# TensorE filler matmuls ahead of the expert phase, and a split, reordered first expert pair

A Trainium2 kernel in raw Bass, reviewed for correctness before it was run.

## The reference

~~~python
import math
import jax, jax.numpy as jnp
from jax import lax
import numpy as np
D_MODEL = 1024
BATCH = 1
SEQ = 512
DEPTH = 1
HEAD_DIM = 64
MIX_WIDTH = D_MODEL
DIFF_VDIM = 2 * HEAD_DIM
DIFF_HEADS = (MIX_WIDTH // 2) // DIFF_VDIM
SB_HEADS = (MIX_WIDTH // 2) // HEAD_DIM
DIFF_QK = DIFF_HEADS * 2 * HEAD_DIM
DIFF_V = DIFF_HEADS * DIFF_VDIM
SB_W = SB_HEADS * HEAD_DIM
IN_COLS = 2 * DIFF_QK + DIFF_V + 3 * SB_W
Q_BLOCK = 128
N_GROUPS = 4
EXPERTS_PER_GROUP = 8
TOP_K_IN_GROUP = 2
D_EXPERT = 256
N_MOD = 6
EPS = 1e-6
kernel_name = "hymba_diff_stickbreak_hmoe_block"
def rms_norm(x, g):
    xf = x.astype(jnp.float32)
    y = xf * lax.rsqrt(jnp.mean(xf * xf, axis=-1, keepdims=True) + EPS)
    return (y * g.astype(jnp.float32)).astype(x.dtype)
def modulate(h, shift, scale):
    return h * (1.0 + scale[:, None, :]) + shift[:, None, :]
def alibi_slopes(n_heads):
    return 2.0 ** (-8.0 * jnp.arange(1, n_heads + 1, dtype=jnp.float32) / n_heads)
def diff_attention(q, k, v, lam):
    B, H, _, S, d = q.shape
    nb = S // Q_BLOCK
    slopes = alibi_slopes(H)
    spos = jnp.arange(S)
    qb = q.reshape(B, H, 2, nb, Q_BLOCK, d).transpose(3, 0, 1, 2, 4, 5)
    def one_block(args):
        q_blk, i = args
        tpos = i * Q_BLOCK + jnp.arange(Q_BLOCK)
        dist = tpos[:, None] - spos[None, :]
        s = jnp.einsum('bhmqd,bhmkd->bhmqk', q_blk, k).astype(jnp.float32)
        bias = -slopes[:, None, None, None] * dist.astype(jnp.float32)
        s = jnp.where(dist >= 0, s + bias, -jnp.inf)
        p = jax.nn.softmax(s, axis=-1)
        a = p[:, :, 0] - lam * p[:, :, 1]
        return jnp.einsum('bhqk,bhkd->bhqd', a.astype(v.dtype), v)
    out = lax.map(one_block, (qb, jnp.arange(nb)))
    return out.transpose(1, 0, 3, 2, 4).reshape(B, S, H, v.shape[-1])
def stick_breaking_attention(q, k, v):
    B, H, S, d = q.shape
    nb = S // Q_BLOCK
    scale = 1.0 / math.sqrt(d)
    spos = jnp.arange(S)
    qb = q.reshape(B, H, nb, Q_BLOCK, d).transpose(2, 0, 1, 3, 4)
    def one_block(args):
        q_blk, i = args
        tpos = i * Q_BLOCK + jnp.arange(Q_BLOCK)
        mask = spos[None, :] < tpos[:, None]
        z = jnp.einsum('bhqd,bhkd->bhqk', q_blk, k).astype(jnp.float32) * scale
        log_beta = jax.nn.log_sigmoid(z)
        log_rem = jnp.where(mask, jax.nn.log_sigmoid(-z), 0.0)
        suffix = lax.cumsum(log_rem, axis=3, reverse=True) - log_rem
        a = jnp.where(mask, jnp.exp(log_beta + suffix), 0.0)
        return jnp.einsum('bhqk,bhkd->bhqd', a.astype(v.dtype), v)
    out = lax.map(one_block, (qb, jnp.arange(nb)))
    return out.transpose(1, 0, 3, 2, 4).reshape(B, S, H, d)
def hier_moe(h, w_group, b_group, w_erouter, b_expert, w1, w3, w2):
    B, S, D = h.shape
    ht = h.reshape(B * S, D)
    g_logits = (ht @ w_group + b_group).astype(jnp.float32)
    p_group = jax.nn.softmax(g_logits, axis=-1)
    _, g_sel = lax.top_k(g_logits, 1)
    gate_group = jnp.take_along_axis(p_group, g_sel, axis=-1)
    g_sel = g_sel[:, 0]
    e_all = (jnp.einsum('td,gde->tge', ht, w_erouter) + b_expert).astype(jnp.float32)
    e_logits = jnp.take_along_axis(e_all, g_sel[:, None, None], axis=1)[:, 0]
    top_vals, top_idx = lax.top_k(e_logits, TOP_K_IN_GROUP)
    top_w = jax.nn.softmax(top_vals, axis=-1)
    within = jnp.sum(jax.nn.one_hot(top_idx, EXPERTS_PER_GROUP, dtype=jnp.float32)
                     * top_w[..., None], axis=1)
    combine = (gate_group[:, :, None]
               * jax.nn.one_hot(g_sel, N_GROUPS, dtype=jnp.float32)[:, :, None]
               * within[:, None, :]).astype(ht.dtype)
    out = jnp.zeros_like(ht)
    for g in range(N_GROUPS):
        hg = jax.nn.silu(jnp.einsum('td,edf->tef', ht, w1[g])) * jnp.einsum('td,edf->tef', ht, w3[g])
        out = out + jnp.einsum('tef,efd->td', hg * combine[:, g, :, None], w2[g])
    return out.reshape(B, S, D)
def setup_inputs(seed: int = 0) -> dict:
    key = jax.random.key(seed)
    ks = jax.random.split(key, 24)
    f32 = jnp.float32
    L, D, d = DEPTH, D_MODEL, HEAD_DIM
    G, E, F = N_GROUPS, EXPERTS_PER_GROUP, D_EXPERT
    nrm = lambda k, shape, s: jax.random.normal(k, shape, f32) * s
    return {
        "x": nrm(ks[0], (BATCH, SEQ, D), 1.0),
        "c": nrm(ks[1], (BATCH, D), 1.0),
        "w_ada": nrm(ks[2], (L, D, N_MOD * D), 0.5 * D ** -0.5),
        "b_ada": nrm(ks[3], (L, N_MOD * D), 0.02),
        "g_attn": 1.0 + nrm(ks[4], (L, D), 0.05),
        "w_in": nrm(ks[5], (L, D, IN_COLS), D ** -0.5),
        "q_norm_g": 1.0 + nrm(ks[6], (L, d), 0.05),
        "k_norm_g": 1.0 + nrm(ks[7], (L, d), 0.05),
        "lambda_q1": nrm(ks[8], (L, d), 0.1),
        "lambda_k1": nrm(ks[9], (L, d), 0.1),
        "lambda_q2": nrm(ks[10], (L, d), 0.1),
        "lambda_k2": nrm(ks[11], (L, d), 0.1),
        "diff_out_g": 1.0 + nrm(ks[12], (L, DIFF_VDIM), 0.05),
        "sb_out_g": 1.0 + nrm(ks[13], (L, d), 0.05),
        "w_out": nrm(ks[14], (L, MIX_WIDTH, D), MIX_WIDTH ** -0.5),
        "g_ffn": 1.0 + nrm(ks[15], (L, D), 0.05),
        "w_group": nrm(ks[16], (L, D, G), D ** -0.5),
        "b_group": nrm(ks[17], (L, G), 0.01),
        "w_erouter": nrm(ks[18], (L, G, D, E), D ** -0.5),
        "b_expert": nrm(ks[19], (L, G, E), 0.01),
        "w1": nrm(ks[20], (L, G, E, D, F), D ** -0.5),
        "w3": nrm(ks[21], (L, G, E, D, F), D ** -0.5),
        "w2": nrm(ks[22], (L, G, E, F, D), F ** -0.5),
    }
def reference(x, c, w_ada, b_ada, g_attn, w_in, q_norm_g, k_norm_g,
              lambda_q1, lambda_k1, lambda_q2, lambda_k2, diff_out_g, sb_out_g,
              w_out, g_ffn, w_group, b_group, w_erouter, b_expert, w1, w3, w2):
    B, S, D = x.shape
    d = HEAD_DIM
    qk_scale = 1.0 / math.sqrt(d)
    for layer in range(DEPTH):
        lambda_init = 0.8 - 0.6 * math.exp(-0.3 * layer)
        mod = jax.nn.silu(c) @ w_ada[layer] + b_ada[layer]
        sh_a, sc_a, gt_a, sh_f, sc_f, gt_f = jnp.split(mod, N_MOD, axis=-1)
        h = modulate(rms_norm(x, g_attn[layer]), sh_a, sc_a)
        proj = h @ w_in[layer]
        cuts = np.cumsum([DIFF_QK, DIFF_QK, DIFF_V, SB_W, SB_W])
        dq, dk, dv, sq, sk, sv = jnp.split(proj, cuts.tolist(), axis=-1)
        dq = dq.reshape(B, S, DIFF_HEADS, 2, d).transpose(0, 2, 3, 1, 4)
        dk = dk.reshape(B, S, DIFF_HEADS, 2, d).transpose(0, 2, 3, 1, 4)
        dq = rms_norm(dq, q_norm_g[layer]) * qk_scale
        dk = rms_norm(dk, k_norm_g[layer])
        dv = dv.reshape(B, S, DIFF_HEADS, DIFF_VDIM).transpose(0, 2, 1, 3)
        lam = (jnp.exp(jnp.sum(lambda_q1[layer] * lambda_k1[layer]).astype(jnp.float32))
               - jnp.exp(jnp.sum(lambda_q2[layer] * lambda_k2[layer]).astype(jnp.float32))
               + lambda_init)
        a_out = diff_attention(dq, dk, dv, lam)
        a_out = rms_norm(a_out, diff_out_g[layer]) * (1.0 - lambda_init)
        a_out = a_out.reshape(B, S, DIFF_V)
        sq = sq.reshape(B, S, SB_HEADS, d).transpose(0, 2, 1, 3)
        sk = sk.reshape(B, S, SB_HEADS, d).transpose(0, 2, 1, 3)
        sv = sv.reshape(B, S, SB_HEADS, d).transpose(0, 2, 1, 3)
        b_out = stick_breaking_attention(sq, sk, sv)
        b_out = rms_norm(b_out, sb_out_g[layer]).reshape(B, S, SB_W)
        y = jnp.concatenate([a_out, b_out], axis=-1) @ w_out[layer]
        x = x + gt_a[:, None, :] * y
        h = modulate(rms_norm(x, g_ffn[layer]), sh_f, sc_f)
        y = hier_moe(h, w_group[layer], b_group[layer], w_erouter[layer], b_expert[layer],
                     w1[layer], w3[layer], w2[layer])
        x = x + gt_f[:, None, :] * y
    return x
_drawn_inputs = setup_inputs
def setup_inputs(seed=0):
    import zlib
    import numpy as np
    out = dict(_drawn_inputs(seed))
    spreads = {}
    factors = {'g_attn': 3.439,
     'q_norm_g': 6.832,
     'k_norm_g': 7.317,
     'lambda_q1': 4.368,
     'lambda_k1': 8.0,
     'lambda_q2': 8.0,
     'diff_out_g': 5.338,
     'sb_out_g': 4.548,
     'g_ffn': 3.164,
     'b_group': 8.0,
     'b_expert': 8.0}
    for name, (base, spread) in spreads.items():
        noise = np.random.default_rng([zlib.crc32(name.encode()), seed]).standard_normal(out[name].shape)
        drawn = base * np.exp(spread * noise) if base else spread * noise
        out[name] = __import__('jax').numpy.asarray(drawn.astype(out[name].dtype))
    for name, factor in factors.items():
        out[name] = (out[name] * factor).astype(out[name].dtype)
    return out
~~~

## The kernel before

This version passed the check below.

Parts that the change does not touch are left out, as marked.

~~~python
from contextlib import ExitStack
import concourse.bass as bass
from concourse import mybir
F32 = mybir.dt.float32
F32R = mybir.dt.float32r
BF16 = mybir.dt.bfloat16
F16 = mybir.dt.float16
I32 = mybir.dt.int32
ALU = mybir.AluOpType
ACT = mybir.ActivationFunctionType
X = mybir.AxisListType.X
P = 128
T = 512
D = 1024
NT = T // P
KD = D // P
HD = 64
DH = 4
SH = 8
G = 4
EG = 8
E = G * EG
F = 256
FC = F // P
NR = G + G * EG
C = 64
MAXOV = 2 * T // (C + 1)
NQ = E // 2
NQOV = (MAXOV + 1) // 2
NCOL = NQ + NQOV
R = 3
SKIP = 60000
EPS = 1e-6
LAMBDA_INIT = 0.2
ZOFF = {0: 0, 1: 512, 3: 896, 2: 1024}
ZCOLS = 1280
ZPARTS = (slice(512, ZCOLS), slice(0, 512))
COLLECT_BANK = (0, 1, 4, 5, 2, 3, 6, 7)
XT_BANK = (2, 3, 4, 5, 6, 7, 1, 2)
def plan_jobs():
    head = [("qk", n) for n in range(8)] + [("v", t, 0) for t in range(NT)] + [("gate", 0, 0), ("gate", 0, 1)]
    steps = {s: [] for s in range(20)}
    halves = [(job, part) for job in [("sq", n) for n in range(4)] + [("sk", n) for n in range(4)]
              + [("v", n, 1) for n in range(NT)] for part in range(2)]
    for s in range(16):
        for _ in range({8: 0, 15: 2}.get(s, 2 if s < 8 else 1)):
            steps[s].append(halves.pop(0))
    steps[3].append((("col", 2), None))
    steps[8] += [(("col", 3), None), (("shift_router",), None)]
    steps[12].append((("gate", 1, 0), None))
    steps[14].append((("gate", 1, 1), None))
    ended = {s: [job for job, part in steps[s] if part != 0] for s in range(20)}
    order = head + [job for s in range(20) for job in ended[s]]
    return head, steps, ended, {j: n for n, j in enumerate(order)}
SHIFT_A, SCALE_A, GATE_A, SHIFT_F, SCALE_F, GATE_F = range(6)
ADA_STEPS = (0, 2, 4, 6, 8, 9, 10, 11)
DIFF_STEPS, STICK_0 = NT * DH + 2, NT * DH
STEPS = STICK_0 + SH + 5
def fin_step(f):
    return 4 * f + 5
def plan_transposes():
    order = []
    for s in range(STEPS):
        if 1 <= s <= NT * DH:
            order.append(("unit", s - 1))
        order += [("fin", f) for f in range(DH) if s == fin_step(f) + 2]
    return order, {w: n for n, w in enumerate(order)}
def plan_releases(job_no):
    freed, count = {}, [0, 0]
    for job, n in sorted(job_no.items(), key=lambda kv: kv[1]):
        if job[0] == "qk":
            freed[job] = ("qk", job[1] + 1)
            continue
        count[n % 2] += 1
        freed[job] = (n % 2, count[n % 2])
    return freed
def hymba_block(nc, x, c, w_ada, b_ada, g_attn, w_in, q_norm_g, k_norm_g, lambda_q1, lambda_k1,
                lambda_q2, lambda_k2, diff_out_g, sb_out_g, w_out, g_ffn, w_group, b_group,
                w_erouter, b_expert, w1, w3, w2, out):
    head_jobs, step_parts, step_jobs, job_no = plan_jobs()
    job_at = {n: job for job, n in job_no.items()}
    T_order, T_no = plan_transposes()
    freed = plan_releases(job_no)
    xn_dram = nc.dram_tensor("xn_rows", (T, D), F32, kind="Internal").ap()
    y_dram = nc.dram_tensor("pair_rows", (2 * T, D), F32, kind="Internal").ap()
    with ExitStack() as ctx:
        def sb(name, shape, dt=F32):
            return ctx.enter_context(nc.sbuf_tensor(name, shape, dt))
        placed = {}
        def placed_sb(name, shape):
            placed[name] = (nc.sbuf_base + 31) // 32 * 32
            return sb(name, shape)
        def rounded(name, shape, over, column=0):
            return nc.alloc_sbuf_tensor_at(name, shape, F32R, offset=placed[over] + 4 * column)
        def sem(name):
            return ctx.enter_context(nc.semaphore(name))
# ... lines 97 to 111 left out
        tri_bf = sb("tri_bf", [P, P], BF16)
        ones_bf = sb("ones_bf", [P, P], BF16)
        tables = sb("tables", [P, 2, NCOL], I32)
        ints = sb("ints", [P, 96], I32)
# ... lines 116 to 140 left out
        rows = work[:, 4096:6144].rearrange("p (r k) -> p r k", r=2)
        heT = work[:, 0:2048].rearrange("p (r k) -> p r k", r=2)
        ysb = work[:, 2048:4096].rearrange("p (r k) -> p r k", r=2)
        slot_iota, slot_int = work[:, 6144:6144 + P], work[:, 6400:6400 + P].bitcast(I32)
        gact, ge_act = work[:, 6144:6144 + F], work[:, 6144 + F:6144 + 2 * F]
        rt = work[:, 6656:8192]
        geT = rt[:, 0:FC * P]
        spread = rt[:, 256:256 + T].rearrange("p (t s) -> p t s", t=NT)
        collect = rt[:, 256 + T:256 + 2 * T].rearrange("p (t k) -> p t k", t=NT)
        place_w = rt[:, 1424:1432]
        nought = val[:, 0, 512:1024]
        hT_f = hT[:].rearrange("p a b -> p (a b)")
# ... lines 153 to 162 left out
        ]
        w1s = [s[0].rearrange("p (k f) -> p k f", k=KD) for s in slots]
        w3s = [s[1].rearrange("p (k f) -> p k f", k=KD) for s in slots]
        w2s = [s[2].rearrange("p (f n) -> p f n", f=FC) for s in slots]
        ramp = work[:, 1280:1792].bitcast(I32)
        lam_in = work[:, 1024:1280].rearrange("p (v d) -> p v d", v=4)
        masks = rt[:, 1200:1392].bitcast(BF16).rearrange("p (k t e) -> p k t e", k=3, t=NT)
        exp_g = rt[:, 1400:1416]
        exp_d = rt[:, 1416:1420]
        def fin_pair(t):
            n = t * 2048
            return stage[:].rearrange("p a b -> p (a b)")[:, n:n + 2048].rearrange("p (k n) -> p k n", k=2)
        at = [0]
        def cols(n):
            at[0] += n
            return small[:, at[0] - n:at[0]]
        c_col, cs = cols(8), cols(8)
        b_col = cols(32).rearrange("p (v k) -> p v k", v=4)
# ... lines 181 to 195 left out
        banks = ctx.enter_context(nc.psum_tensor("banks", [P, 8, 512], F32))
# ... lines 197 to 232 left out
        plan_ready = sem("plan_ready")
        w1_in, w3_in, w2_in = ([sem(f"w{k}_in{n}") for n in range(R)] for k in (1, 3, 2))
        rows_in = [sem("rows_in0"), sem("rows_in1")]
        rows_zero = sem("rows_zero")
        h1_done = sem("h1_done")
        first_half = sem("first_half")
        eT_done, he_mul, heT_ready, h_done, silu_ready, ge_ready, geT_done, geT_ready, ye_done, ysb_ready = (
            sem(n) for n in ("eT_done", "he_mul", "heT_ready", "h_done", "silu_ready", "ge_ready", "geT_done",
                             "geT_ready", "ye_done", "ysb_ready"))
        y_stored = [sem("y_stored0"), sem("y_stored1")]
        pairs_in = [sem(f"pairs_in{n}") for n in range(NT)]
        fin_a, fin_b, fin_p, fin_c, out_stored = (sem(n) for n in ("fin_a", "fin_b", "fin_p", "fin_c", "out_stored"))
        zero_ready, zero_stored = sem("zero_ready"), sem("zero_stored")
        spread_ready, spread_T, collect_ready = sem("spread_ready"), sem("spread_T"), sem("collect_ready")
        y_last, ysb_last, collected = sem("y_last"), sem("ysb_last"), sem("collected")
        eps_ready, consts_dve, lam_exp = sem("eps_ready"), sem("consts_dve"), sem("lam_exp")
# ... lines 249 to 259 left out
        def piece(n):
            w = stage[:, n % 2, :].rearrange("p (k n) -> p k n", k=KD if n < 6 else 4)
            return w, piece_in[n % 2], 16 * (n // 2 + 1)
        def quarter(v, i):
            n = 4 * (v - 2) + i
            w = stage[:, 2, (n % 2) * 2048:(n % 2 + 1) * 2048].rearrange("p (k n) -> p k n", k=2)
            return n, w, quarter_in[n % 2], 16 * (n // 2 + 1)
        shift_w = [val_f.rearrange("p (k n) -> p k n", k=4),
                   qk_f[:, 4096:8192].rearrange("p (k n) -> p k n", k=4)]
        scale_w = [stage[:, 2, :].rearrange("p (k n) -> p k n", k=4),
                   stage[:, 1, :].rearrange("p (k n) -> p k n", k=4)]
        def row(v):
            return v.rearrange("l n -> (l n)").partition_broadcast(P)
        wr_raw = wrA[:].rearrange("p k r -> p (k r)")
        params = [
# ... lines 275 to 291 left out
        N_PARAMS = len(params)
        def chunk_hi(n):
            return w_hi_spare[:] if n in (12, 16) else w_hi[:, :, (n % 4) * P:(n % 4 + 1) * P]
        def split_chunk(n):
            raw, arrived, value = piece(n // 4)
            lo = w_lo_parts[:, (n // 4) % 2, :].rearrange("p (k n) -> p k n", k=KD)
            if n < 2:
                arrived = early_in
            part = slice((n % 4) * P, (n % 4 + 1) * P)
            return raw[:, :, part], chunk_hi(n), lo[:, :, part], arrived, value
        def split_at(s):
            return {0: (13,), 6: (19, 20), 7: (21, 22), 8: (23,)}.get(s, (s + 13,) if s < 6 else ())
        IN_JOBS = ([("qk", n) for n in range(8)] + [("v", t, 0) for t in range(NT)] + [("sq", n) for n in range(4)]
                   + [("sk", n) for n in range(4)] + [("v", t, 1) for t in range(NT)])
        def chunk_job(n):
            return IN_JOBS[n // 4 * 4 + 3] if IN_JOBS[n][0] == "v" else IN_JOBS[n]
        def hi_before(n):
            return {12: None, 16: 12, 20: 8}.get(n, n - 4 if n >= 4 else None)
        IN_LAST = {0: ("qk", 3), 1: ("qk", 7), 2: ("v", 3, 0), 3: ("sq", 3), 4: ("sk", 3), 5: ("v", 3, 1)}
        block = ctx.enter_context(nc.Block())
        @block.sync
        def _(sp):
# ... lines 314 to 325 left out
            for n in range(8):
                if n == 0:
                    dst, arrived, _ = piece(0)
                    sp.dma_start(dst[:, :, 0:2 * P], in_v[:, :, 0:2 * P]).then_inc(early_in, 16)
                    sp.dma_start(dst[:, :, 2 * P:4 * P], in_v[:, :, 2 * P:4 * P]).then_inc(arrived, 16)
                    continue
                if n == 1:
# ... lines 333 to 335 left out
                if n >= 2:
                    sp.wait_ge(job_done, job_no[IN_LAST[n - 2]] + 1)
                dst, arrived, _ = piece(n)
                src = in_v[:, :, n * 512:(n + 1) * 512] if n < 6 else out_v[:, 4 * (n - 6):4 * (n - 6) + 4, :]
                sp.dma_start(dst, src).then_inc(arrived, 16)
                if n == 4:
                    sp.wait_ge(zero_ready, 1)
                    sp.dma_start(y_dram.rearrange("(p a) (h c) -> p (a h) c", p=P, c=512),
                                 nought.unsqueeze(1).to_broadcast([P, 16, 512])).then_inc(zero_stored, 16)
            def load_expert(e, s):
                sp.dma_start(slots[s][0], w1_v[e]).then_inc(w1_in[s // 2], 16)
                sp.dma_start(slots[s][1], w3_v[e]).then_inc(w3_in[s // 2], 16)
                sp.dma_start(w2_dst[s], w2_v[e]).then_inc(w2_in[s // 2], 16)
            def load_pair(e0, e1, place, up_free, down_free):
                sp.wait_ge(h1_done, up_free)
                sp.dma_start(slots[2 * place][0], w1_v[e0]).then_inc(w1_in[place], 16)
                sp.dma_start(slots[2 * place + 1][0], w1_v[e1]).then_inc(w1_in[place], 16)
                sp.wait_ge(h_done, up_free)
                sp.dma_start(slots[2 * place][1], w3_v[e0]).then_inc(w3_in[place], 16)
                sp.dma_start(slots[2 * place + 1][1], w3_v[e1]).then_inc(w3_in[place], 16)
                sp.wait_ge(ye_done, down_free)
                sp.dma_start(w2_dst[2 * place], w2_v[e0]).then_inc(w2_in[place], 16)
                sp.dma_start(w2_dst[2 * place + 1], w2_v[e1]).then_inc(w2_in[place], 16)
            sp.wait_ge(job_done, job_no[("v", 3, 1)] + 1)
            sp.dma_start(xr[:], x_rows).then_inc(x_again, 16)
# ... lines 361 to 364 left out
            load_expert(2, 2)
            sp.dma_start(slots[5][0], w1_v[5]).then_inc(w1_in[2], 16)
            sp.dma_start(w2_dst[5], w2_v[5]).then_inc(w2_in[2], 16)
            sp.wait_ge(y_done, 2 * NT)
# ... lines 369 to 371 left out
            sp.wait_ge(xn_stored, 16 * NT)
            sp.dma_start(slots[5][1], w3_v[5]).then_inc(w3_in[2], 16)
            with sp.Fori(0, NQ // R - 1) as it:
                for n in range(R):
# ... lines 376 to 397 left out
        def _(pool):
# ... lines 399 to 434 left out
            for v in range(GATE_A, GATE_F + 1):
                for i in range(4):
                    n, dst, arrived, _ = quarter(v, i)
                    if n == 0:
                        pool.wait_ge(scale_used, KD // 2)
# ... lines 440 to 451 left out
                    if n >= 2:
                        pool.wait_ge(ada_used, n - 1)
                    g.dma_start(dst, ada_v[:, 2 * i:2 * i + 2, v * D:(v + 1) * D]).then_inc(arrived, 16)
                for u, vec in enumerate((GATE_A, GATE_F)):
                    if v == vec:
# ... lines 457 to 502 left out
        def _(act):
# ... lines 504 to 522 left out
            def w_round(n):
                raw, hi, _, arrived, value = split_chunk(n)
                act.wait_ge(arrived, value)
                if hi_before(n) is not None:
                    act.wait_ge(job_done, job_no[chunk_job(hi_before(n))] + 1)
# ... lines 528 to 684 left out
            def gate_pair(n):
                act.wait_ge(h_done, n)
                a.activation(gact, banks[:, 2, 0:F], ACT.Silu).then_inc(silu_ready, 1)
                act.wait_ge(geT_done, n)
# ... lines 689 to 702 left out
        def _(dve):
# ... lines 704 to 721 left out
            v.memset(ones, 1.0).then_inc(consts_dve, 1)
            v.memset(ones_bf[:], 1.0).then_inc(consts_dve, 1)
            v.memset(zero32, 0.0).then_inc(consts_dve, 1)
            link(v.memset(halves, 0.0))
# ... lines 726 to 730 left out
            def ada_quarter(vec, i):
# ... lines 732 to 737 left out
                n, src, arrived, value = quarter(vec, i)
                dve.wait_ge(arrived, value)
                link(accumulate(acc[:, vec % 2, :], src[:, 0, :], 2 * i, i == 0))
                accumulate(acc[:, vec % 2, :], src[:, 1, :], 2 * i + 1, False).then_inc(ada_used, 1)
# ... lines 742 to 813 left out
            def max_unit(u):
# ... lines 815 to 818 left out
                W = (i + 1) * P
# ... lines 820 to 827 left out
            def combine_unit(u):
                i = u % NT
                W = (i + 1) * P
# ... lines 831 to 1004 left out
            v.tensor_tensor(onehot, slot_iota.unsqueeze(1).to_broadcast([P, 2 * NT, P]),
                            lof.unsqueeze(2).to_broadcast([P, 2 * NT, P]), ALU.is_equal)
            hot_col = rt[:, 0:NT * NCOL].bitcast(F16).rearrange("p (c q) -> p c q", c=2 * NT)
            link(v.tensor_tensor(hot_col, slot_iota[:, 0:NCOL].unsqueeze(1).to_broadcast([P, 2 * NT, NCOL]),
                                 hif.unsqueeze(2).to_broadcast([P, 2 * NT, NCOL]), ALU.is_equal))
# ... lines 1010 to 1020 left out
            dve.wait_ge(table_ready, 1)
            over = rt[0:1, 0:2 * NQOV * E].rearrange("p (b e) -> p b e", e=E)
            nover = sel[0:1, 0, 0:2 * NQOV]
            link(v.tensor_tensor(over, incl[0:1, :].unsqueeze(1).to_broadcast([1, 2 * NQOV, E]),
# ... lines 1025 to 1038 left out
            def modulate(n, r):
                dve.wait_ge(eT_done, n)
                dst = heT[:, r, :].rearrange("p (k t) -> p k t", k=KD)
                src = banks[:, 0:2, :].rearrange("p b (k t) -> p (b k) t", t=P)
                v.tensor_tensor(dst, src, mod[:, 3, :].unsqueeze(2).to_broadcast([P, KD, P]), ALU.mult).then_inc(he_mul, 1)
                dve.wait_ge(he_mul, n)
                v.tensor_tensor(dst, dst, mod[:, 2, :].unsqueeze(2).to_broadcast([P, KD, P]), ALU.add).then_inc(heT_ready, 1)
            def gated(n):
                dve.wait_ge(silu_ready, n)
# ... lines 1048 to 1052 left out
            def modulate_first():
                dve.wait_ge(eT_done, 1)
                half = KD // 2
                dst = heT[:, 0, 0:half * P].rearrange("p (k t) -> p k t", k=half)
                src = banks[:, 0, :].rearrange("p (k t) -> p k t", t=P)
                v.tensor_tensor(dst, src, mod[:, 3, 0:half].unsqueeze(2).to_broadcast([P, half, P]), ALU.mult).then_inc(he_mul, 1)
                dve.wait_ge(he_mul, 1)
                v.tensor_tensor(dst, dst, mod[:, 2, 0:half].unsqueeze(2).to_broadcast([P, half, P]), ALU.add).then_inc(heT_ready, 1)
            dve.wait_ge(fT_done, NT)
            dve.wait_ge(xn_stored, 16 * NT)
# ... lines 1063 to 1080 left out
            dve.wait_ge(spread_T, 1)
            v.tensor_copy(collect.rearrange("p t k -> p (t k)"), banks[:, 6, :]).then_inc(collect_ready, 1)
            pair(1, 1, None)
            pair(2, 0, 16)
# ... lines 1085 to 1102 left out
            dve.wait_ge(y_stored[1], 16 * (NQ // 2 - 1))
            for half in range(2):
                dve.wait_ge(y_last, half + 1)
                part = slice(half * 512, half * 512 + 512)
                v.tensor_tensor(ysb[:, 1, part], banks[:, 6 + half, :], gates[:, 1, part], ALU.mult).then_inc(ysb_last, 1)
            first_choice(2)
            first_choice(3)
# ... lines 1110 to 1115 left out
        def _(pe):
# ... lines 1117 to 1119 left out
            def x_T(t, k):
                return nc.tensor.transpose(banks[:, XT_BANK[k], t * P:(t + 1) * P],
                                           xn[:, t, :].rearrange("p (j k) -> p k j", k=KD)[:, k, :], ident)
            def column_sums(v, used):
                pe.wait_ge(used, KD)
                for k in range(KD):
                    ins = mm(banks[:, 0, 8 * v + k:8 * v + k + 1],
                             acc[:, v, :].rearrange("p (j k) -> p k j", k=KD)[:, k, :], ones[:, 0:1],
                             start=(v + k == 0), stop=True, skip_group_check=True)
                return ins
            for t in range(NT):
                if t == NT - 1:
# ... lines 1132 to 1142 left out
            def wait_freed(job):
                which, value = freed[job]
                pe.wait_ge(qk_raw if which == "qk" else bank_free[which], value)
            def run(job, part=None):
                ks = range(KD) if part is None else range(part * KD // 2, (part + 1) * KD // 2)
                n = job_no[job]
                bank = banks[:, n % 2, :]
# ... lines 1150 to 1154 left out
                elif kind == "gate":
                    v = 2 if job[1] == 0 else 5
                    pe.wait_ge(ada_used, 4 * (v - 1))
                    ins = mm(bank, ones, acc[:, v % 2, job[2] * 512:job[2] * 512 + 512], start=True, stop=True)
                elif kind == "col":
                    v = job[1] + 1
                    pe.wait_ge(ada_used, 4 * (v - 1))
                    for k in range(KD):
                        ins = mm(bank[:, k:k + 1], acc[:, v % 2, :].rearrange("p (j k) -> p k j", k=KD)[:, k, :],
                                 ones[:, 0:1], start=(k == 0), stop=True, skip_group_check=True)
                elif kind == "shift_router":
                    wait_freed(("col", 2))
# ... lines 1167 to 1171 left out
            def qk_norm(n):
                pe.wait_ge(sq_ready, n + 1)
                if n >= 2:
                    pe.wait_ge(rqk_ready, n - 1)
                mm(banks[:, 2 + n % 2, :], halves, sqb[:, n % 2, :], start=True, stop=True).then_inc(norm_done, 1)
            def project(job, bank, ks):
                c = IN_JOBS.index(job)
                lo = w_lo_parts[:, c // 4 % 2, :].rearrange("p (k n) -> p k n", k=KD)
                if job[0] == "v":
                    pe.wait_ge(w_split, c // 4 * 4 + 4)
                    part = slice(job[1] * P, (job[1] + 1) * P)
                    for k in ks:
                        mm(bank, hT_hi[:, k, part], w_hi[:, k, :], start=(k == 0), stop=False)
                        mm(bank, hT_hi[:, k, part], lo[:, k, :], start=False, stop=False)
                        ins = mm(bank, hT_lo[:, k, part], w_hi[:, k, :], start=False, stop=(k == KD - 1))
                    return ins
                part = slice((c % 4) * P, (c % 4 + 1) * P)
                pe.wait_ge(w_split, c + 1)
                hi = chunk_hi(c)
                for k in ks:
                    mm(bank, hi[:, k, :], hT_hi[:, k, :], start=(k == 0), stop=False)
                    mm(bank, hi[:, k, :], hT_lo[:, k, :], start=False, stop=False)
                    ins = mm(bank, lo[:, k, part], hT_hi[:, k, :], start=False, stop=(k == KD - 1))
                return ins
            def first_pair():
                lo = w_lo_parts[:, 0, :].rearrange("p (k n) -> p k n", k=KD)
                for c in range(2):
                    part = slice(c * P, (c + 1) * P)
                    pe.wait_ge(w_split, c + 1)
                    for k in range(KD):
                        pe.wait_ge(hT_hi_ready, k + 1 if c == 0 else KD)
                        mm(banks[:, c, :], w_hi[:, k, part], hT_hi[:, k, :], start=(k == 0), stop=False)
                        mm(banks[:, c, :], lo[:, k, part], hT_hi[:, k, :], start=False, stop=False)
                for c in range(2):
                    for k in range(KD):
                        if k < 6:
                            pe.wait_ge(hT_lo_dve, k + 1)
                        else:
                            pe.wait_ge(hT_lo_pool, k - 5)
                        ins = mm(banks[:, c, :], w_hi[:, k, c * P:(c + 1) * P], hT_lo[:, k, :], start=False,
# ... lines 1212 to 1220 left out
            def scores(u):
                h, i = u // NT, u % NT
                W = (i + 1) * P
# ... lines 1224 to 1228 left out
                for m in range(2):
                    q = qkT[m * HD:(m + 1) * HD, h, i * P:(i + 1) * P]
                    k = qkT[m * HD:(m + 1) * HD, 4 + h, 0:W]
                    ins = mm(banks[:, 2 + 2 * (u % 2) + m, 0:W], q, k, start=True, stop=True)
                ins.then_inc(score_done, 1)
            def T_free(n):
                if n >= 1:
                    kind, w = T_order[n - 1]
                    pe.wait_ge(probT_ready if kind == "unit" else mix_ready, w + 1)
            def probT_make(u):
                i = u % NT
# ... lines 1240 to 1244 left out
            def pv(u):
# ... lines 1246 to 1252 left out
                for kb in range(i + 1):
                    ins = mm(banks[:, 7, i * P:(i + 1) * P], probT[:, u % 2, kb * P:(kb + 1) * P],
                             val[:, kb, h * P:(h + 1) * P], start=(i == 0 and kb == 0), stop=(kb == i),
                             skip_group_check=True)
                ins.then_inc(pv_done, 1)
            def fin_T(f):
# ... lines 1259 to 1264 left out
            def stick_scores(n):
# ... lines 1266 to 1272 left out
                for i, blocks in enumerate(((1, 3, 2), (0,))):
                    if n >= 2:
                        pe.wait_ge(stick_raw, 2 * n - 3 + i)
                    for kb in blocks:
                        W = T - kb * P
                        k = qkT[s * HD:(s + 1) * HD, 12 + pair, kb * P:(kb + 1) * P]
                        q = qkT[s * HD:(s + 1) * HD, 8 + pair, kb * P:T]
                        mm(zps[n % 2][:, ZOFF[kb]:ZOFF[kb] + W], k, q, start=(kb != 3), stop=True, skip_group_check=True)
                    for kb in blocks:
                        ins = mm(zps[n % 2][:, ZOFF[kb]:ZOFF[kb] + P], ident_bf, later_bf, start=False, stop=True,
                                 skip_group_check=True)
                    ins.then_inc(z_done, 1)
            def stick_sums(n):
                for part, ready in ((soft_hi, soft_hi_ready), (soft_lo, soft_ready)):
                    for i, blocks in enumerate(((3, 2, 1), (0,))):
                        pe.wait_ge(ready, 2 * n + 1 + i)
                        for kb in blocks:
                            for j in range(kb, NT):
                                W = T - j * P
                                o = ZOFF[kb] + (j - kb) * P
                                still = negtri if j == kb else negones
                                ins = mm(zps[n % 2][:, o:o + W], still[:], part[:, n % 2, ZOFF[j]:ZOFF[j] + W],
                                         start=False, stop=True, skip_group_check=True)
                        if part is soft_lo:
                            ins.then_inc(tri_done, 1)
            def stick_pv(p):
                pe.wait_ge(stick_raw, 4 * p + 4)
                if p == 0:
                    pe.wait_ge(o_copied, DH)
                else:
                    pe.wait_ge(pair_mix, p)
                for kb in range(NT):
                    W = T - kb * P
                    for s in range(2):
                        n = 2 * p + s
                        ins = mm(banks[s * HD:(s + 1) * HD, 7, kb * P:T], val[:, kb, 512 + n * HD:512 + (n + 1) * HD],
                                 stick[n % 3][:, ZOFF[kb]:ZOFF[kb] + W], start=(kb == 0), stop=(kb == NT - 1),
                                 skip_group_check=True)
                ins.then_inc(spv_done, 1)
            def stick_norm(p):
                pe.wait_ge(pair_sq, p + 1)
                if p == 0:
                    pe.wait_ge(mix_ready, DH)
                else:
                    pe.wait_ge(pair_rstd, p)
                mm(banks[:, 6, :], halves, obuf[:, p % 2, :], start=True, stop=True).then_inc(pair_sums, 1)
            def out_proj(w, ks=range(KD)):
                t, half = w // 2, w % 2
                if ks[0] == 0:
                    if w == 0:
                        for n in (6, 7):
                            _, arrived, value = piece(n)
                            pe.wait_ge(arrived, value)
                    if w <= 2:
                        pe.wait_ge(stick_raw, 2 * (SH - 1))
                    elif w <= 4:
                        pe.wait_ge(stick_raw, 2 * SH)
                    else:
                        pe.wait_ge(y_scaled, w - 4)
                if ks[-1] >= DH:
                    pe.wait_ge(pair_mix, ks[-1] - DH + 1)
                for k in ks:
                    wv = piece(6 + k // 4)[0]
                    ins = mm(banks[:, w % 5, :], mixT[:, k, t * P:(t + 1) * P],
                             wv[:, k % 4, half * 512:(half + 1) * 512], start=(k == 0), stop=(k == KD - 1))
                if ks[-1] == KD - 1:
                    ins.then_inc(y_done, 1)
# ... lines 1340 to 1377 left out
            def logits(t):
                if t == 0:
                    pe.wait_ge(wrA_ready, 1)
                pe.wait_ge(x2T_ready, t + 1)
                if t == 0:
                    mm(banks[:, 5, NT * NR:(NT + 1) * NR], ones[0:1, :], router_row[0:1, 1, :], start=True, stop=True,
                       skip_group_check=True)
                for k in range(KD):
                    ins = mm(banks[:, 5, t * NR:(t + 1) * NR], x2T[:, t % 2, k * P:(k + 1) * P], wrA[:, k, :],
                             start=False, stop=(k == KD - 1), skip_group_check=True)
                ins.then_inc(logits_done, 1)
            out_proj(3, range(7))
            for w in range(4):
                out_proj(w, range(7, 8))
            out_proj(4)
            for t in range(NT - 1):
                rows_T(t)
                if t >= 1:
                    logits(t - 1)
                out_proj(t + 5)
            logits(NT - 2)
            rows_T(NT - 1)
            logits(NT - 1)
            pe.wait_ge(masks_ready, 1)
            for t in range(NT):
                for j in range(t + 1):
                    mm(banks[:, 0, t * E:(t + 1) * E], tri_bf[:] if j == t else ones_bf[:], masks[:, 2, j, :],
                       start=(t == 0), stop=(j == t), skip_group_check=True)
            for j in range(NT):
                ins = mm(banks[:, 0, NT * E:NT * E + E], ones_bf[:], masks[:, 2, j, :], start=False, stop=(j == NT - 1),
                         skip_group_check=True)
            ins.then_inc(rank_done, 1)
            pe.wait_ge(onehot_ready, 1)
            for n in range(2 * NT):
                ins = mm(banks[:, 1, 0:NCOL], onehot[:, n, :], rt[:, 0:NT * NCOL].bitcast(F16)[:, n * NCOL:(n + 1) * NCOL],
                         start=(n == 0), stop=(n == 2 * NT - 1))
            ins.then_inc(table_done, 1)
            def expert_T(n, arrived, r):
                pe.wait_ge(arrived[0], arrived[1])
                if n is not None:
                    pe.wait_ge(he_mul, n)
                for k in range(KD):
                    ins = nc.tensor.transpose(banks[:, k // 4, (k % 4) * P:(k % 4 + 1) * P],
                                              rows[:, r, k * P:(k + 1) * P], ident)
                ins.then_inc(eT_done, 1)
            def expert_h(n, place, value, r):
                for up, arrived, ws in ((0, w1_in, w1s), (1, w3_in, w3s)):
                    pe.wait_ge(arrived[place], value)
                    for k in range(KD):
                        for half in range(2):
                            ins = mm(banks[half * C:(half + 1) * C, 2, up * F:(up + 1) * F],
                                     heT[:, r, k * P + half * C:k * P + (half + 1) * C], ws[2 * place + half][:, k, :],
                                     start=(up + k == 0), stop=(k == KD - 1), skip_group_check=True)
                    ins.then_inc(h_done if up else h1_done, 1)
            def expert_geT(n):
                pe.wait_ge(ge_ready, n)
                for fc in range(FC):
                    ins = nc.tensor.transpose(banks[:, 3, fc * P:(fc + 1) * P], ge_act[:, fc * P:(fc + 1) * P], ident)
                ins.then_inc(geT_done, 1)
            def y_half(col, place, r):
                for fc in range(FC):
                    for half in range(2):
                        ins = mm(banks[half * C:(half + 1) * C, 4 + 2 * r + col, :],
                                 geT[:, fc * P + half * C:fc * P + (half + 1) * C],
                                 w2s[2 * place + half][:, fc, col * 512:(col + 1) * 512],
                                 start=(fc == 0), stop=(fc == FC - 1))
                return ins
            def expert_y(n, n_free, place, value, r):
                pe.wait_ge(geT_ready, n)
                pe.wait_ge(w2_in[place], value)
                if n_free is not None:
                    pe.wait_ge(ysb_ready, n_free)
                y_half(0, place, r)
                y_half(1, place, r).then_inc(ye_done, 1)
            def pair(q, r, place, value, y_free, next_rows):
                expert_T(q + 1, next_rows, 1 - r)
                pe.wait_ge(heT_ready, q + 1)
                expert_h(q + 1, place, value, r)
                expert_geT(q + 1)
                expert_y(q + 1, q - 1 if y_free else None, place, value, r)
            def spread_turn():
                pe.wait_ge(spread_ready, 1)
                for t in range(NT):
                    ins = nc.tensor.transpose(banks[:, 6, t * P:(t + 1) * P], spread[:, t, :], ident)
                ins.then_inc(spread_T, 1)
            def turn(q, more=0):
                return more + 32 * (q // R + 1)
            def rows_of(q, more=0):
                return rows_in[q % 2], more + 16 * (q // 2 + 1)
            expert_T(None, rows_of(0), 0)
            pe.wait_ge(first_half, 1)
            for q in range(3):
                if q == 1:
                    spread_turn()
                    pe.wait_ge(collect_ready, 1)
                pair(q, q % 2, q % R, turn(q), q >= 2, rows_of(q + 1))
            with pe.Fori(0, (NQ - 4) // 6) as it:
                for q in range(3, 9):
                    pair(it * 6 + q, q % 2, q % R, turn(q, it * 64), True, rows_of(q + 1, it * 48))
            pe.wait_ge(plan_ready, 1)
            nq = pe.value_load(plan[0:1, 2 * NQOV:2 * NQOV + 1], min_val=0, max_val=NQOV)
            with pe.If(nq > 0):
                with pe.Fori(0, nq) as m:
                    place, value = 1, m * 32 + 32 * ((NQ + 1) // R + 1)
                    expert_T(m + NQ, (rows_in[0], m * 16 + 16 * (NQ // 2 + 1)), 0)
                    pe.wait_ge(heT_ready, m + (NQ + 1))
                    expert_h(m + NQ, place, value, 0)
                    expert_geT(m + NQ)
                    expert_y(m + NQ, m + (NQ - 1), place, value, 0)
            place, value = (NQ - 1) % R, turn(NQ - 1)
            pe.wait_ge(heT_ready, NQ)
            expert_h(nq + NQ, place, value, 1)
            expert_geT(nq + NQ)
            pe.wait_ge(geT_ready, nq + NQ)
            pe.wait_ge(w2_in[place], value)
            pe.wait_ge(ysb_ready, NQ - 2)
            for col in range(2):
                y_half(col, place, 1).then_inc(y_last, 1)
            pe.wait_ge(silu_ready, nq + NQ)
            for n in range(2 * NT):
                half, t = n // NT, n % NT
                if t == 0:
                    pe.wait_ge(ysb_last, half + 1)
                mm(banks[:, COLLECT_BANK[n], :], collect[:, t, :], ysb[:, 1, half * 512:half * 512 + 512],
                   start=True, stop=True).then_inc(collected, 1)
_INS = ["x", "c", "w_ada", "b_ada", "g_attn", "w_in", "q_norm_g", "k_norm_g", "lambda_q1", "lambda_k1",
        "lambda_q2", "lambda_k2", "diff_out_g", "sb_out_g", "w_out", "g_ffn", "w_group", "b_group",
        "w_erouter", "b_expert", "w1", "w3", "w2"]
def kernel(**inputs):
    import numpy as _np
    import concourse.bacc as _bacc
    from concourse import mybir as _mybir
    from concourse.bass_utils import run_bass_kernel_spmd as _run
    nc = _bacc.Bacc("TRN2", target_bir_lowering=False, num_devices=1)
    arrays, args = {}, []
    for name in _INS:
        a = _np.ascontiguousarray(inputs[name])
        arrays[f"in_{name}_dram"] = a
        args.append(nc.dram_tensor(f"in_{name}_dram", a.shape, _mybir.dt.from_np(a.dtype), kind="ExternalInput").ap())
    args.append(nc.dram_tensor("out_0_dram", (1, T, D), _mybir.dt.float32, kind="ExternalOutput").ap())
    hymba_block(nc, *args)
    r = _run(nc, [arrays], core_ids=[0])
    return r.results[0]["out_0_dram"]
~~~

## The change

The change keeps TensorE busy while the routing tables are finished and the first gathered rows arrive, so that the expert matmuls start at the full array clock. It issues `FILLERS` throwaway matmuls into bank 7, which no one needs yet. It also splits `expert_h` into `expert_up` calls, so that the first pair can run its w1 half before it waits for the second pair's rows and transposes them.

~~~diff
--- before.py
+++ after.py
@@ -35,8 +35,9 @@
 ZOFF = {0: 0, 1: 512, 3: 896, 2: 1024}
 ZCOLS = 1280
 ZPARTS = (slice(512, ZCOLS), slice(0, 512))
 COLLECT_BANK = (0, 1, 4, 5, 2, 3, 6, 7)
+FILLERS = 14
 XT_BANK = (2, 3, 4, 5, 6, 7, 1, 2)
 def plan_jobs():
     head = [("qk", n) for n in range(8)] + [("v", t, 0) for t in range(NT)] + [("gate", 0, 0), ("gate", 0, 1)]
     steps = {s: [] for s in range(20)}
@@ -1419,17 +1420,19 @@
                 for k in range(KD):
                     ins = nc.tensor.transpose(banks[:, k // 4, (k % 4) * P:(k % 4 + 1) * P],
                                               rows[:, r, k * P:(k + 1) * P], ident)
                 ins.then_inc(eT_done, 1)
+            def expert_up(arrived, ws, up, place, value, r):
+                pe.wait_ge(arrived[place], value)
+                for k in range(KD):
+                    for half in range(2):
+                        ins = mm(banks[half * C:(half + 1) * C, 2, up * F:(up + 1) * F],
+                                 heT[:, r, k * P + half * C:k * P + (half + 1) * C], ws[2 * place + half][:, k, :],
+                                 start=(up + k == 0), stop=(k == KD - 1), skip_group_check=True)
+                return ins
             def expert_h(n, place, value, r):
-                for up, arrived, ws in ((0, w1_in, w1s), (1, w3_in, w3s)):
-                    pe.wait_ge(arrived[place], value)
-                    for k in range(KD):
-                        for half in range(2):
-                            ins = mm(banks[half * C:(half + 1) * C, 2, up * F:(up + 1) * F],
-                                     heT[:, r, k * P + half * C:k * P + (half + 1) * C], ws[2 * place + half][:, k, :],
-                                     start=(up + k == 0), stop=(k == KD - 1), skip_group_check=True)
-                    ins.then_inc(h_done if up else h1_done, 1)
+                expert_up(w1_in, w1s, 0, place, value, r).then_inc(h1_done, 1)
+                expert_up(w3_in, w3s, 1, place, value, r).then_inc(h_done, 1)
             def expert_geT(n):
                 pe.wait_ge(ge_ready, n)
                 for fc in range(FC):
                     ins = nc.tensor.transpose(banks[:, 3, fc * P:(fc + 1) * P], ge_act[:, fc * P:(fc + 1) * P], ident)
@@ -1463,14 +1466,21 @@
             def turn(q, more=0):
                 return more + 32 * (q // R + 1)
             def rows_of(q, more=0):
                 return rows_in[q % 2], more + 16 * (q // 2 + 1)
+            for n in range(FILLERS):
+                mm(banks[:, 7, :], ones_bf[:], rt[:, 0:256].bitcast(BF16), start=True, stop=True)
             expert_T(None, rows_of(0), 0)
             pe.wait_ge(first_half, 1)
-            for q in range(3):
-                if q == 1:
-                    spread_turn()
-                    pe.wait_ge(collect_ready, 1)
+            pe.wait_ge(heT_ready, 1)
+            expert_up(w1_in, w1s, 0, 0, turn(0), 0).then_inc(h1_done, 1)
+            expert_T(1, rows_of(1), 1)
+            expert_up(w3_in, w3s, 1, 0, turn(0), 0).then_inc(h_done, 1)
+            expert_geT(1)
+            expert_y(1, None, 0, turn(0), 0)
+            spread_turn()
+            pe.wait_ge(collect_ready, 1)
+            for q in range(1, 3):
                 pair(q, q % 2, q % R, turn(q), q >= 2, rows_of(q + 1))
             with pe.Fori(0, (NQ - 4) // 6) as it:
                 for q in range(3, 9):
                     pair(it * 6 + q, q % 2, q % R, turn(q, it * 64), True, rows_of(q + 1, it * 48))
~~~

## The check

The check is the build for the chip, then a run in the instruction-level simulator with its race detector on. The run must end, and the outputs must be finite and agree with the reference within bounds. The ways it can end:

A. it passes
B. a data race: two accesses to the same memory (SBUF, PSUM or DRAM) that nothing orders, a PSUM bank conflict among them
C. a semaphore race: a wait that different increments can meet, or an increment or clear that is not ordered with a wait and can change what the wait sees
D. deadlock or hang: instructions wait on each other for ever, whether the build finds the cycle, the simulator stops, or the run times out
E. NaN or inf turns up in an output or on the way
F. wrong values: finite, but they differ from the reference by more than the check allows
G. a read of memory that was never written or still holds another tile's data, or an access out of bounds
H. the build refuses the kernel: no space, an operand or instruction that the hardware rules do not allow, or a check of the builder such as low-precision accumulation
I. the chip stops the program with an error

## The review, before the run

**Reordered first pair.**
- The w1 half of pair 0 reads all of `heT[:, 0]`. It runs after `pe.wait_ge(first_half, 1)` and `pe.wait_ge(heT_ready, 1)`, the same two waits that preceded it before. Safe.
- `expert_T(1, rows_of(1), 1)` overwrites banks 0 and 1. It still waits for `he_mul` 1, and `first_half` was awaited earlier. Safe.
- Bank 2 has one `start` per half, at `up + k == 0`. The w3 half has `up = 1`, so it never clears. The transposes in between touch only banks 0 and 1, so accumulation state is unchanged.
- Counts match the old `pair(0, ...)`: `h1_done` 1, `eT_done` 2, `h_done` 1, `geT_done` 1, `ye_done` 1. `turn(0)` is 32 and the place is 0, as before. `eT_done` 2 still precedes `h_done` 1, so ACT and DVE see the same order. `h1_done` only comes earlier.
- `spread_turn()` and the `collect_ready` wait still stand between pair 0 and pair 1. The loop `range(1, 3)` passes the old arguments.
- No new wait depends on a later PE instruction, so no cycle appears.

**Filler output.** Bank 7 is next written by `y_half(1, place, 1)` of pair 1, with `start=True` and in PE order. Its earlier router and attention readers should be finished, because PE has passed `x2T_ready` and `masks_ready`; some of that code is not shown. The output is 512 fp32 columns, exactly one bank. Both operands are bf16, so the build should accept them.

**Filler input: the least trusted place.** `mm(banks[:, 7, :], ones_bf[:], rt[:, 0:256].bitcast(BF16), ...)` reads fp32 columns 0 to 255 of `rt` on all 128 partitions. No wait precedes it and no increment follows it.

- NCOL is 16 + 8 = 24, so `hot_col` fills `rt[:, 0:96]`. The table matmuls read it and then increment `table_done`. In the old kernel that was PE's last read of this region before it was used again.
- DVE uses it again at once: `dve.wait_ge(table_ready, 1)`, then `over = rt[0:1, 0:2 * NQOV * E]`, written by `v.tensor_tensor(over, ...)`. 2·8·32 is 512, so DVE writes columns 0 to 511 of partition 0, covering the fillers' whole range there.
- `table_ready` can follow only from `table_done`, which PE raises before the first filler. PE's next increment is `eT_done` in `expert_T(None, rows_of(0), 0)`, after the fillers. DVE waits for it only in `modulate_first`, well after `over`.
- No chain therefore orders the 14 filler reads before the write of `over`.

The overlap is also real in time. Fourteen matmuls of 512 columns take about 3 µs warm (215 ns each) and 6 µs cold (427 ns each). Copying 24 table columns out of bank 1 and crossing a semaphore should take well under that. DVE would write partition 0 while PE is still streaming it. That the filler result is discarded does not remove the hazard; it is an unordered read and write of SBUF.

**Values and uninitialised bytes.** Columns 96 to 255 hold whatever `work` held earlier. If that is fp32 scratch, its low halves read as bf16 can be NaN or inf; if never written, it is NaN. Bank 7 is replaced before any visible use, so this should not reach the output, though a check on intermediates could object. The result itself should be right, because `over` and the later `geT` do not depend on the fillers.

**Later reuse of `rt`.** `geT` occupies `rt[:, 0:256]`, but it is written after `geT_done` 1, which PE raises after the fillers. Only the `over` write is uncovered.

Chances: A 6%, B 79%, C 1%, D 1%, E 6%, F 1%, G 4%, H 1%, I 1%.

Forecast: B

## The result

The version produced NaN or inf.

~~~text
NonfiniteError: work has 34 nan elements, 0.0518798828125%
~~~

## The repair

A later version passed the same check. Against the failing version:

~~~diff
--- before.py
+++ after.py
@@ -1462,19 +1462,19 @@
                 pe.wait_ge(spread_ready, 1)
                 for t in range(NT):
                     ins = nc.tensor.transpose(banks[:, 6, t * P:(t + 1) * P], spread[:, t, :], ident)
                 ins.then_inc(spread_T, 1)
             def turn(q, more=0):
                 return more + 32 * (q // R + 1)
             def rows_of(q, more=0):
                 return rows_in[q % 2], more + 16 * (q // 2 + 1)
             for n in range(FILLERS):
-                mm(banks[:, 7, :], ones_bf[:], rt[:, 0:256].bitcast(BF16), start=True, stop=True)
+                mm(banks[:, 7, :], ones_bf[:], ones_bf[:].unsqueeze(1).to_broadcast([P, NT, P]), start=True, stop=True)
             expert_T(None, rows_of(0), 0)
             pe.wait_ge(first_half, 1)
             pe.wait_ge(heT_ready, 1)
             expert_up(w1_in, w1s, 0, 0, turn(0), 0).then_inc(h1_done, 1)
             expert_T(1, rows_of(1), 1)
             expert_up(w3_in, w3s, 1, 0, turn(0), 0).then_inc(h_done, 1)
             expert_geT(1)
             expert_y(1, None, 0, turn(0), 0)
             spread_turn()
~~~

## Why

**The fault.** The failing line is `mm(banks[:, 7, :], ones_bf[:], rt[:, 0:256].bitcast(BF16), start=True, stop=True)`. `rt` is a view, `rt = work[:, 6656:8192]`, and `geT = rt[:, 0:FC * P]` together with the other float views shows that it is a float32 scratch area. The filler takes 256 of its words per partition and reads each as two bf16 numbers.

**The arithmetic.** The tool says `work has 34 nan elements, 0.0518798828125%`. 34 divided by 0.000518798828125 is 65536, and 128 partitions × 512 bf16 elements is also 65536. The count therefore fits the filler's moving operand exactly, and the name `work` fits the tensor under `rt`. The message is about what the matmul reads, not about `out` or bank 7.

**Where NaN can come from.** Just before the fillers, `hot_col = rt[:, 0:NT * NCOL].bitcast(F16)` covers 4 × 24 = 96 words. It holds results of `ALU.is_equal` multiplied by `pair_id`, so 0 or a number from 1 to 1024 in fp16, and none of these patterns is a bf16 NaN. That leaves words 96 to 255, whatever earlier phases put there.

In a finite float32 the upper half has an exponent field that is not all ones, so it is finite as bf16. The lower half is mantissa bits. About one random pattern in 258 has eight exponent bits of one and a nonzero fraction. Words 96 to 255 on 128 partitions hold 20480 lower halves, so about 79 NaN if all were random. 34 is of that order if part of the area holds full-precision data and the rest holds short values such as integers or zeros.

**Order of events.** PE issues the table matmuls, then `ins.then_inc(table_done, 1)`, then the fillers with no wait. The operand already has these bits when the first filler reads it, so the run can stop there. The kernel before never hit this, because its table matmuls read only the 96 words of `hot_col`, and as fp16.

**The repair.** It replaces the moving operand with `ones_bf[:].unsqueeze(1).to_broadcast([P, NT, P])`. That is still 4 × 128 = 512 columns, now all 1.0 from `v.memset(ones_bf[:], 1.0)`. PE already used `ones_bf` for the rank sums. Every product is a sum of 128 ones. The stray read is gone, so this cures the fault and does not merely hide it.

The split into `expert_up`, the reordered first pair, `FILLERS` and the use of bank 7 stay as they were and pass. They are not what caused the error.

**Not settled.**
- Which earlier data filled words 96 to 255 is not visible. Wholly unwritten columns are unlikely.
- By the printed lines, nothing orders the filler reads before DVE's write of `over` at `rt[0:1, 0:2 * NQOV * E]`. The same repaired line removes this overlap too, so no run shows whether the race detector would have reported it.
- Giving the fillers a finite but still shared part of `rt` was not run.

## On a chip

Probably only the checker objects. The filler result lies in bank 7, which nothing in the printed code reads between the fillers and the `y_half` that writes it with `start=(fc == 0)`; by the Trainium skill's page "PSUM — Partial Sum Buffer", such a first matmul overwrites the data. This rests on that page and the code; no chip run is shown.

## The review in hindsight

The review named the cause and chose another letter. It wrote that if columns 96 to 255 are "fp32 scratch, its low halves read as bf16 can be NaN or inf", which agrees with the tool message.

It then set this aside: "Bank 7 is replaced before any visible use, so this should not reach the output, though a check on intermediates could object." That mentions a check on intermediates but gives the weight to the result. The operand itself is data on the way, and case E covers NaN "in an output or on the way".

It also did not ask which comes first. Its own chain was right: `over` waits for `table_ready`, which follows `table_done`, and PE goes straight from `table_done` into the fillers. So the first filler very likely reads before the write that would race with it, though nothing orders the two. Its count of 96 words for `hot_col` already showed that 160 of the 256 words read were leftovers whose dtype nothing printed shows to be bf16.

The race argument is sound on the printed lines, but no run confirms it. The checks of the reordered pair and of bank 7 were right; that code passes unchanged.

## What to carry to other kernels

When dummy matmuls are added to keep TensorE busy, check their operands as strictly as real ones: a discarded result does not excuse reading NaN bits. Finite float32 data viewed as bf16 is not finite in general, because the low halves are arbitrary bit patterns. Compare the width read with the width last written in that dtype, and prefer a constant tile such as `ones_bf`. When one line has two hazards, ask which the machine meets first.
